# A change to a kernel

A Trainium2 kernel in raw Bass. Each change is traced through the code before it is run; then its result is given, and at the end why.

## The inputs

From the reference program:

~~~python
D_MODEL = 1024
BATCH = 1
SEQ = 512
DEPTH = 1
D_BRANCH = 512
N_BRANCHES = 3
EPS = 1e-6
GMLP_CHUNK = 128
GMLP_GROUPS = 4
GMLP_GDIM = D_BRANCH // GMLP_GROUPS
GLA_HEADS = 4
GLA_DK = D_BRANCH // 2 // GLA_HEADS
GLA_DV = D_BRANCH // GLA_HEADS
GLA_GATE_RANK = 16
GLA_GATE_TAU = 16.0
GLA_CHUNK = 64
DSA_HEADS = 4
DSA_HDIM = D_BRANCH // DSA_HEADS
DSA_IDX_HEADS = 4
DSA_IDX_DIM = 64
DSA_QBLOCK = 128
DSA_TOPK_MAX = 256
N_BUCKETS = 32
MAX_DISTANCE = 128
N_GROUPS = 4
EXPERTS_PER_GROUP = 4
N_EXPERTS = N_GROUPS * EXPERTS_PER_GROUP
D_EXPERT = 256
TOPK_IN_GROUP = 2
IN_SIZES = (
    D_BRANCH, D_BRANCH,
    GLA_HEADS * GLA_DK, GLA_HEADS * GLA_DK,
    GLA_HEADS * GLA_DV, GLA_HEADS * GLA_DV,
    GLA_GATE_RANK,
    DSA_HEADS * DSA_HDIM, DSA_HEADS * DSA_HDIM, DSA_HEADS * DSA_HDIM,
    DSA_IDX_HEADS * DSA_IDX_DIM, DSA_IDX_DIM, DSA_IDX_HEADS,
    N_BRANCHES * D_MODEL,
)
N_IN = sum(IN_SIZES)
N_META = 16
BLOCK_Q = 128
META_PAD = BLOCK_Q - N_META
def setup_inputs(seed=0):
    out = dict(first_inputs(seed))
    for name, value in second_inputs(seed + 1).items():
        if name != "x":
            out[name + "_2"] = value
    return out
def setup_inputs(seed=0):
    import zlib
    import numpy as np
    out = dict(_drawn_inputs(seed))
    spreads = {}
    factors = {'gmlp_ln_g': 4.503,
     'gmlp_ln_b': 22.964,
     'gmlp_b_s': 2.959,
     'gla_b_gate': 6.052,
     'gla_norm_g': 3.163,
     'dsa_qnorm_g': 8.0,
     'dsa_knorm_g': 8.0,
     'b_branch_gate': 4.775,
     'b_group': 51.369,
     'b_router': 44.499,
     'b_forget_2': 4.888,
     'g_ffn2_post_2': 3.684,
     'rel_bias': 4.629}
    for name, (base, spread) in spreads.items():
        noise = np.random.default_rng([zlib.crc32(name.encode()), seed]).standard_normal(out[name].shape)
        drawn = base * np.exp(spread * noise) if base else spread * noise
        out[name] = __import__('jax').numpy.asarray(drawn.astype(out[name].dtype))
    for name, factor in factors.items():
        out[name] = (out[name] * factor).astype(out[name].dtype)
    return out
~~~

## The kernel

This version passes the check below. Parts that the changes do not touch are left out, as marked.

~~~python
from contextlib import ExitStack
import numpy as np
import concourse.bass as bass
from concourse import mybir
F32 = mybir.dt.float32
F32R = mybir.dt.float32r
ALU = mybir.AluOpType
ACT = mybir.ActivationFunctionType
AX = mybir.AxisListType.X
P = 128
D = 1024
SQ_OWN = 3
KT = D // P
SEQ = 512
META = 16
TALL = SEQ + META
NTOK = SEQ // P
DB = 512
BT = DB // P
EPS = 1e-6
RING = 3
CH = 2048
# ... lines 23 to 33 left out
CHUNK = 64
# ... lines 35 to 39 left out
(Q2, K2, V2, F2, CB2, CC2, CI2, GA2, GC2) = np.cumsum([0, 512, 512, 512, 8, 512, 512, 512, 1024]).tolist()
# ... lines 41 to 50 left out
CONV_ROW = 48
# ... lines 52 to 57 left out
class PsumWalk:
# ... lines 59 to 61 left out
        self.more = 0
    def claim(self):
        if self.g >= SLOTS:
            self.eng.wait_ge(self.free[self.g % SLOTS], self.g // SLOTS + self.more)
# ... lines 66 to 69 left out
    def arrive(self):
        self.eng.wait_ge(self.ready[self.g % SLOTS], self.g // SLOTS + 1 + self.more)
        return self.g % SLOTS
    def release(self, ins):
        ins.then_inc(self.free[self.g % SLOTS], 1)
        self.g += 1
    def skip(self, n=1):
        self.g += n
    def wait_released(self, g):
        self.eng.wait_ge(self.free[g % SLOTS], g // SLOTS + 1 + self.more)
    def wait_made(self, g):
        self.eng.wait_ge(self.ready[g % SLOTS], g // SLOTS + 1 + self.more)
class Link:
    def __init__(self, eng, sem):
        self.eng, self.sem, self.n, self.more = eng, sem, 0, 0
    def mark(self, ins):
        self.n += 1
        ins.then_inc(self.sem, 1)
        return self.n
    def wait(self, n=None):
        self.eng.wait_ge(self.sem, (self.n if n is None else n) + self.more)
    def __call__(self, ins):
        self.mark(ins)
        self.wait()
# ... lines 94 to 97 left out
def build(nc, a, one_hot, out):
    with ExitStack() as ctx:
        BASE = 1280
        names = {}
        def at(name, off, shape, dt=F32):
            names[name] = off
            return nc.alloc_sbuf_tensor_at(name, [P] + list(shape), dt, offset=off)
        def sem(name):
            return ctx.enter_context(nc.semaphore(name))
        PS = ctx.enter_context(nc.psum_tensor("PS", [P, SLOTS, 2, 512], F32))
        B = BASE
        w_raw = at("w_raw", B, [RING, CH])
        w_lo = at("w_lo", B, [RING, CH], F32R); B += RING * CH * 4
        w_hi = at("w_hi", B, [RING, CH], F32R); B += RING * CH * 4
# ... lines 112 to 121 left out
        outside = at("outside", B, [P]); B += 512
        C1 = at("C1", B, [P]); B += 512
# ... lines 124 to 132 stand in the diff
        c_act = at("c_act", B, [KT]); B += 32
        iw = at("iw", B, [NTOK, 4]); B += 64
        b_fox = at("b_fox", B, [8]); B += 32
        relb = at("relb", B, [4]); B += 32
        eps = at("eps", B, [8]); B += 32
# ... lines 138 to 151 left out
        def ar(name, off, shape, dt=F32):
            assert off + int(np.prod(shape)) * 4 <= room, (name, off, room)
            return at(name, A0 + off, shape, dt)
# ... lines 155 to 203 left out
        kk = ar("kk", 12288, [2, SEQ])
        kkT = ar("kkT", 49152, [2, NTOK, P])
# ... lines 206 to 211 stand in the diff
        mt1 = ar("mt1", 73728, [2, SEQ])
        yacc = ar("yacc", 0, [KT, TALL])
# ... lines 214 to 218 left out
        TML = ar("TML", 16384, [NTOK, KT, P], F32R)
# ... lines 220 to 241 left out
        m_raw, m_lo, m_hi = [], [], []
        for x, off in enumerate([BASE + 16384 * q for q in range(3)] + [A0 + 81920, A0 + 49152, A0 + 16384]):
# ... lines 244 to 270 stand in the diff
        free = [sem(f"psum_free{s}") for s in range(SLOTS)]
        w_in_sem = [sem(f"chunk_landed{s}") for s in range(RING)]
        hi_done = sem("chunk_hi_done")
        split = sem("chunk_split")
        begun = sem("chunk_begun")
# ... lines 276 to 309 left out
        gla_act = sem("exp_done")
        exp_arg = sem("exp_argument_ready")
        negF_ready = sem("forget_sums_ready")
# ... lines 313 to 318 left out
        yh_ready = sem("y_hi_ready")
# ... lines 320 to 352 left out
        P1 = [("fm", D_IQ), ("tm", A_V), ("tm", A_V + 256), ("fm", A_U), ("fm", A_U + 256),
              ("tm", G_V), ("tm", G_V + 256), ("fm", G_Q), ("fm", G_K), ("fm", G_R), ("fm", G_R + 256),
              ("fm", D_Q), ("fm", D_Q + 256), ("fm", D_K), ("fm", D_K + 256), ("tm", D_V), ("tm", D_V + 256)]
# ... lines 356 to 358 left out
        MOD_PE = (1, 3, 5)
        MODS_AT = [2] + [1] * 14 + [0] * 2
# ... lines 361 to 371 stand in the diff
        block = ctx.enter_context(nc.Block())
        def mod_dve(n):
# ... lines 374 to 380 left out
        def _(sp):
            count = [0, 0]
# ... lines 383 to 389 stand in the diff
            def cols(name, c0):
                load(wk(name)[:, :, c0:c0 + 256], KT, 256)
            def load_mod(n):
                if 4 <= n < MOD1 and n - 4 not in MOD_PE:
                    sp.wait_ge(mod_used, mod_dve(n - 4) + 1)
                elif 4 <= n < MOD1:
                    g = MOD_TILE + n - 4
                    sp.wait_ge(ready[g % SLOTS], g // SLOTS + 1)
                elif n >= MOD1 + 2:
                    sp.wait_ge(mod_used, mod_dve(n - 2) + 1)
                dst, landed, _ = mod_slot(n)
                sp.dma_start(dst, wk("w_mod")[:, :, 256 * n:256 * n + 256]).then_inc(landed, 16)
            def row(name, r, n, tile, src=None):
                s = src if src is not None else a[name].rearrange("a (r n) -> (a r) n", n=P)
# ... lines 404 to 421 left out
            sp.dma_start(meta_sb[0:META, :], a["meta_tokens_2"]).then_inc(oh_in, 16)
# ... lines 423 to 433 left out
            sp.dma_start(b_fox[0:8, 0:1], a["b_forget_2"].rearrange("a h -> h a")).then_inc(small_in, 16)
# ... lines 435 to 453 left out
            sp.dma_start(ln_rows[:, 0, :], a["gmlp_ln_g"][0:1, :].to_broadcast([P, DB])).then_inc(gm_in, 16)
            sp.dma_start(ln_rows[:, 1, :], a["gmlp_ln_b"][0:1, :].to_broadcast([P, DB])).then_inc(gm_in, 16)
# ... lines 456 to 537 left out
        def _(pool):
# ... lines 539 to 541 left out
            pool.memset(eps[:, 0:1], EPS).then_inc(consts, 1)
            pool.memset(eps[:, 1:2], 1.0).then_inc(consts, 1)
            pool.wait_ge(consts, 5)
            pool.affine_select(out=ident[:, :], in_=ident[:, :], compare_op=ALU.not_equal, fill=1.0, base=0,
                               pattern=[[-1, P]], channel_multiplier=1).then_inc(consts, 1)
            pool.affine_select(out=tri[:, :], in_=ones[:, :], compare_op=ALU.is_ge, fill=0.0, base=0,
                               pattern=[[1, P]], channel_multiplier=-1).then_inc(consts, 1)
# ... lines 549 to 556 stand in the diff
            assert RING * (rounds + 1) == BEFORE_MOE
            with pool.Fori(0, rounds) as i:
                for s in range(RING):
                    split_chunk(RING + s, s, i)
# ... lines 561 to 565 left out
            rounds = (NCHUNK - BEFORE_MOE) // RING
            with pool.Fori(0, rounds) as i:
                for s in range(RING):
                    split_chunk(BEFORE_MOE + s, s, i)
            for c in range(BEFORE_MOE + RING * rounds, NCHUNK):
                split_chunk(c, c % RING)
        @block.tensor
        def _(pe):
            W = PsumWalk(pe, ready, free)
            mm = nc.tensor.matmul
            cur = {"c": 0, "more": 0}
            def begin_chunk():
                c = cur["c"]
# ... lines 579 to 584 stand in the diff
                if cur["fresh"]:
                    ins.then_inc(begun, 1)
                    cur["fresh"] = False
# ... lines 588 to 592 left out
                return ins
            def outs_of(s, T):
                return [(PS[:, s, b, 0:n], slice(c0, c0 + n)) for b, (c0, n) in enumerate(halves(T))]
# ... lines 596 to 602 stand in the diff
                        cs = slice(P * m, P * m + P)
                        if cur["h"] is not None and m == 0:
                            pe.wait_ge(hl_ready, cur["h"] + k + 1)
                        ins = three(outs_of(s, T), (hi[:, k, cs], lo[:, k, cs]), (rh(k), rl_(k)), k == 0, k == nk - 1)
# ... lines 607 to 609 left out
                cur["h"] = None
            def h_operands(t0_, T):
                return (lambda k: HH[:, k, t0_:t0_ + T]), (lambda k: HL[:, k, t0_:t0_ + T])
# ... lines 613 to 619 stand in the diff
                        for n, (l, r) in enumerate(((HH, hi), (HH, lo), (HL, hi))):
                            ins = product(PS[0:tn, s, 0, 0:256], l[:, k, t_0:t_0 + tn], r[:, k, :],
# ... lines 622 to 625 left out
            hcount = {"sq": 0, "sum": 0, "hl": 0, "hsq": 0, "mod": 0, "rs": 0}
            cur["h"] = None
# ... lines 628 to 649 left out
            def spread_root(T):
                hcount["rs"] += 1
                pe.wait_ge(rs_ready, hcount["rs"])
# ... lines 653 to 754 left out
            def head_norms(n):
# ... lines 756 to 764 left out
                pe.wait_ge(rs_ready, hcount["rs"])
# ... lines 766 to 846 left out
            def merge(n_br, yh, yl, t0_):
                rh_, rl_ = h_operands(t0_, SEQ)
                for mq in range(2):
                    c0, g0 = cur["c"], W.g
                    def body(n, n_static):
                        for _ in range(2):
                            fm_chunk(KT, 2, rh_, rl_, SEQ)
                        if n_static is not None:
                            if mq == 0 and n_static == 0:
                                ycount["yl"] += BT * n_br
                                pe.wait_ge(yl_ready, ycount["yl"])
                        fm_chunk(BT, 4, lambda k: yk(yh, n, k), lambda k: yk(yl, n, k), SEQ)
                    def yk(y, n, k):
                        if isinstance(n, int):
                            return y[:, BT * n + k, :]
                        return y[:, bass.ds(n * BT + k, 1), :].rearrange("p a n -> p (a n)")
                    body(0, 0)
                    with pe.Fori(0, n_br - 1) as i:
                        cur["c"], W.g = c0 + 3, g0 + 8
                        cur["more"], W.more = i * 3, i * 2
                        body(i + 1, None)
                    cur["c"], W.g = c0 + 3 * n_br, g0 + 8 * n_br
                    cur["more"], W.more = 0, 0
# ... lines 870 to 933 left out
            def gate_up_half(u, half):
# ... lines 935 to 945 left out
                lo = m_lo[x][:, :].rearrange("p (g k f) -> p g k f", g=2, k=4)
# ... lines 947 to 991 left out
            def swiglu(units, T, t0_):
# ... lines 993 to 997 left out
                def down(n, par, more=0):
                    pe.wait_ge(moe_act, base + n + 1 + more)
# ... lines 1000 to 1058 left out
            def fox_transposes(x):
                m, i = FOX[x]
                pe.wait_ge(pn2_ready, x + 1)
                for part in range(1 if i < NTOK - 1 else 2):
                    s = W.claim()
                    for e in range(2) if i < NTOK - 1 else (part,):
                        src = pr2[:, x % 3, e, :]
# ... lines 1066 to 1091 left out
            at_step = {"n": 0}
            def fox_step():
                n = at_step["n"]
                at_step["n"] += 1
                if n == 8:
                    for g in range(1, 5):
                        W.wait_released(W.g - g)
                if n < len(FOX):
                    fox_logits(*FOX[n])
                if 0 <= n - 2 < len(FOX):
                    fox_transposes(n - 2)
                if 0 <= n - 4 < len(FOX) and FOX[n - 4][1] % 2 == 1:
                    fox_values(n - 4)
            for n_p, (kind, c0) in enumerate(P2):
# ... lines 1106 to 1114 left out
                if n_p == FOX_FROM:
                    W.wait_released(W.g - 1)
                    pe.wait_ge(negF_ready, 1)
# ... lines 1118 to 1142 left out
        def _(act):
# ... lines 1144 to 1147 left out
            def ps(s, T=SEQ):
                return PS[:, s, 0, 0:T] if T <= 512 else PS[:, s, 0:2, 0:T // 2]
            def sv(ap, T):
                return ap if T <= 512 else ap.rearrange("p (b n) -> p b n", b=2)
# ... lines 1152 to 1158 left out
            def norm(T, src, shift=None, split=True, tiles=True):
                for k in range(KT):
# ... lines 1161 to 1165 left out
                    af(Hf[:, k, 0:T], src(k), ACT.Square).then_inc(sq_ready, 1)
# ... lines 1167 to 1170 left out
            def shift_and_split(T, shift=None):
                for k in range(KT):
# ... lines 1173 to 1179 left out
                    af(HH[:, k, 0:T], Hf[:, k, 0:T], ACT.Copy).then_inc(hh_ready, 1)
            hi = {"c": 0, "rounds": 0}
            def next_hi():
                c = hi["c"]
                if c >= NCHUNK:
                    return
                rounds = hi["rounds"]
                act.wait_ge(w_in_sem[c % RING], 16 * (c // RING + 1) + rounds * 16)
                if c >= RING:
                    act.wait_ge(begun, c - 1 + rounds * RING)
                af(w_hi[:, c % RING, :], w_raw[:, c % RING, :], ACT.Copy).then_inc(hi_done, 1)
                hi["c"] += 1
# ... lines 1192 to 1215 left out
            def tm(dst, c0, func=ACT.Copy):
                for t in range(NTOK):
                    evac(dst[:, t, c0:c0 + 256], func, src=lambda s: PS[:, s, 0, 0:256])
            def fm(dst, m0, func=ACT.Copy):
# ... lines 1220 to 1227 left out
            for n, (_, c0) in enumerate(P1):
                if n == n_p1 - 1:
                    evac(wsT[:, :, :], src=lambda s: PS[:, s, 0, :].rearrange("p (g t) -> p g t", g=4))
                    act.wait_ge(var_ready, 1)
                    af(rstd[:, :], mv[:, :, 1], ACT.Sqrt, bias=eps[:, 0:1]).then_inc(std_ready, 1)
# ... lines 1233 to 1286 left out
            L.wait()
            for j in range(2):
                L.mark(af((t0, t1)[j][:, :], (t0, t1)[j][:, :], ACT.Exp, scale=-1.0))
            L.wait()
            for j in range(2):
                af((t0, t1)[j][:, :], (t0, t1)[j][:, :], ACT.Ln, bias=eps[:, 1:2]).then_inc(gla_act, 1)
            seq = 0
            for j in range(2):
                for _ in range(7):
                    seq += 1
                    act.wait_ge(exp_arg, seq)
# ... lines 1298 to 1303 left out
                    af(bb, bb, ACT.Exp, scale=1.0 / 16).then_inc(gla_act, 1)
# ... lines 1305 to 1307 left out
            act.wait_ge(exp_arg, seq + 1)
            af(ebl[:, :, :], ebl[:, :, :], ACT.Exp, scale=1.0 / 16).then_inc(gla_act, 1)
            W.skip(7)
            for h in range(4):
                evac(og[:, h, :].rearrange("p (c b t) -> p b c t", b=2, t=CHUNK),
                     src=lambda s: PS[:, s, :, 0:SEQ // 2].rearrange("p b (c t) -> p b c t", t=CHUNK))
            head_norms(4)
            def merge(srcs, yh, sg_, n_br, bias):
                n_["ysrc"] += 1
                act.wait_ge(y_src, n_["ysrc"])
                for n, y in enumerate(srcs):
                    af(yh[:, n, :], y, ACT.Copy).then_inc(yh_ready, 1)
                for mq in range(2):
                    g0 = W.g
                    def body(n):
                        for m in range(4):
                            if m % 2 == 0:
                                next_hi()
                            if not (mq == 0 and isinstance(n, int)):
                                W.wait_released(g_base[0] - 4 + m)
                            k = {} if bias is None else {"bias": bias(n, 4 * mq + m)}
                            evac(sg_[:, m, :], ACT.Sigmoid, **k)
                        next_hi()
                        W.skip(4)
                    g_base = [g0]
                    c0 = hi["c"]
                    if mq == 0:
                        act.wait_ge(yl_ready, n_["yl"])
                    body(0)
                    with act.Fori(0, n_br - 1) as i:
                        W.g = g0 + 8
                        g_base[0] = g0 + 8
                        W.more = i * 2
                        hi["c"], hi["rounds"] = c0 + 3, i
                        body(i + 1)
                    W.more = 0
                    hi["c"], hi["rounds"] = c0 + 3 * n_br, 0
                    W.g = g0 + 8 * n_br
            def merged_split():
                n_["merged"] += 1
                act.wait_ge(merged_ready, n_["merged"])
                for k in range(KT):
                    af(HH[:, k, 0:SEQ], Hf[:, k, 0:SEQ], ACT.Copy).then_inc(hh_ready, 1)
# ... lines 1351 to 1364 left out
            for k in range(KT):
# ... lines 1366 to 1370 left out
                af(Hf[:, k, 0:SEQ], Hf[:, k, 0:SEQ], ACT.Identity, bias=modc[:, 24 + k:25 + k]).then_inc(h2_ready, 1)
            def expert_hi(c):
                x = c % M_SLOTS
                act.wait_ge(m_landed[x], 32 * (c // M_SLOTS + 1))
                af(m_hi[x][:, :], m_raw[x][:, :], ACT.Copy).then_inc(m_hi_done, 1)
            evac(rrow[0:20, :], src=lambda s: PS[0:20, s, 0, :])
            for t in range(NTOK):
# ... lines 1378 to 1381 left out
                af(TMH[:, t, :, :].rearrange("p k (m a) -> p m a k", a=16),
                   PS[:, s, :, :].rearrange("p b (m a k) -> p (b m) a k", a=16, k=KT), ACT.Copy).then_inc(tmh_ready, 1)
# ... lines 1384 to 1386 left out
            for k in range(KT):
# ... lines 1388 to 1391 left out
                act.sem_inc(xs_hi, 1)
                W.skip(1)
                if k == 1:
                    act.wait_ge(ex_ready, 1)
                    L(af(rt[:, 0, :, :], rt[:, 0, :, :], ACT.Exp))
                    af(rt[:, 15, :, 0:1], rt[:, 15, :, 0:1], ACT.Exp).then_inc(ex_done, 1)
            act.wait_ge(sched_ready, 1)
            def block_hi(blk):
                j = act.value_load(sched[0:1, 0, blk:blk + 1], min_val=0, max_val=NTOK - 1)
                af(XBH[:, blk % 2, :, :].rearrange("p k n -> p (k n)"),
                   XSH[:, bass.ds(j, 1), :, :].rearrange("p j k n -> p (j k n)"), ACT.Copy).then_inc(xb_hi, 1)
# ... lines 1403 to 1409 left out
            def act_rows(u):
# ... lines 1411 to 1413 left out
                af(m_aT[:, :, :].rearrange("p k n -> p (k n)"), PS[:, 1, u % 2, 0:256], ACT.Copy).then_inc(at_ready, 1)
# ... lines 1415 to 1418 left out
            for n in range(UNITS):
# ... lines 1420 to 1428 left out
                if n % N_GRP == 0 and n // N_GRP >= N_GRP:
                    sorted_y = n // N_GRP - N_GRP
                    act.wait_ge(y_added, sorted_y + N_GRP)
                    af(YSH[:, sorted_y, :], ysort[:, sorted_y, :], ACT.Copy).then_inc(ysh_ready, 1)
            act.wait_ge(y_added, BLOCKS)
            af(YSH[:, NTOK - 1, :], ysort[:, NTOK - 1, :], ACT.Copy).then_inc(ysh_ready, 1)
# ... lines 1435 to 1437 left out
            def swiglu(units, T, last=False):
# ... lines 1439 to 1453 left out
                with act.Fori(0, pairs) as i:
                    W.g, W.more = g0, i * 6
                    hi["c"], hi["rounds"] = c0, i * 2
                    for _ in range(2):
                        gates(True)
                        next_hi()
                        W.skip(KT)
                W.g, W.more = g0 + 24 * pairs, 0
                hi["c"], hi["rounds"] = c0 + 6 * pairs, 0
                for n in range(2 * pairs, units):
                    if n + 1 < units:
                        gates(True)
                    next_hi()
                    W.skip(KT)
            norm(TALL, every)
# ... lines 1469 to 1492 stand in the diff
                act.wait_ge(max_ready, x + 1)
                for e in range(2):
                    if e == 0 or i == NTOK - 1:
                        s = W.arrive()
                    src = PS[:, s, e, 0:n_all] if i < NTOK - 1 else PS[:, s, :, :].rearrange("p b n -> p (b n)")[:, 0:n_all]
                    c = 2 * x + e
                    ins = af(pr2[:, x % 3, e, 0:n_all], src, ACT.Exp, bias=nmax[:, c:c + 1], scale=0.125, accum_out=den[:, c:c + 1])
# ... lines 1500 to 1520 left out
            at_step = {"n": 0}
            def fox_step():
                n = at_step["n"]
                at_step["n"] += 1
                if n < len(FOX):
                    fox_exp(n)
                if 0 <= n - 2 < len(FOX):
                    fox_hi(n - 2)
                if 0 <= n - 4 < len(FOX) and FOX[n - 4][1] % 2 == 1:
                    fox_out(n - 4)
            for x, c0 in enumerate(KQV):
                next_hi()
                for t in range(2 if x % 3 < 2 else 5):
# ... lines 1534 to 1536 left out
                    if x % 3 == 0:
                        ins = af(sv(kh[:, m, :], TALL), ps(s, TALL), ACT.Copy)
                    elif x % 3 == 1:
                        ins = af(qh[:, m, :], ps(s), ACT.Copy)
                    else:
# ... lines 1542 to 1553 stand in the diff
            W.skip(8)
            norm(SEQ, y_real, split=False)
            norm(SEQ, real, tiles=False)
            swiglu(FF_UNITS, SEQ, last=True)
            norm(SEQ, y_real, split=False)
            for t in range(NTOK):
                for half in range(2):
                    s = W.arrive()
                    ins = af(o_tok[:, t, 512 * half:512 * half + 512], ps(s), ACT.Copy)
                    W.release(ins)
                    W.wait_released(W.g - 1)
                    act.sem_inc(o_ready, 1)
        @block.vector
        def _(dve):
# ... lines 1568 to 1570 left out
            tt, ts, stt = v_.tensor_tensor, v_.tensor_scalar, v_.scalar_tensor_tensor
            n_ = {"r": 0, "hh": 0, "mod": 0, "hn": 0, "sq": 0, "p": 0, "y": 0}
            def ps(s, T=SEQ):
                return PS[:, s, 0, 0:T] if T <= 512 else PS[:, s, 0:2, 0:T // 2]
            def sv(ap, T):
                return ap if T <= 512 else ap.rearrange("p (b n) -> p b n", b=2)
            def h_lo(T):
                for k in range(KT):
                    n_["hh"] += 1
                    dve.wait_ge(hh_ready, n_["hh"])
                    tt(HL[:, k, 0:T], Hf[:, k, 0:T], HH[:, k, 0:T].bitcast(F32), ALU.subtract).then_inc(hl_ready, 1)
# ... lines 1582 to 1598 left out
            def apply_rms(T, src, gain, post=None, split=True):
# ... lines 1600 to 1608 left out
                if post is not None:
                    L.wait()
                    W.wait_released(W.g - 1)
                    for k in range(KT):
                        n_["r"] += 1
                        tt(post(k), post(k), Hf[:, k, 0:T], ALU.add).then_inc(r_ready, 1)
# ... lines 1615 to 1617 left out
            def mod_products():
# ... lines 1619 to 1629 left out
                stt(o, raw[:, KT - 1, :], c_act[:, KT - 1:KT], o, ALU.mult, ALU.add).then_inc(macc_ready, 1)
                dve.wait_ge(macc_ready, d + 1)
                dve.sem_inc(mod_used, 1)
# ... lines 1633 to 1639 left out
            dve.sem_inc(cols_ready, 1)
# ... lines 1641 to 1647 left out
            dve.sem_inc(dist_ready, 1)
# ... lines 1649 to 1682 left out
            for n, (kind, _) in enumerate(P1):
# ... lines 1684 to 1686 left out
                if n == n_p1 - 1:
# ... lines 1688 to 1692 left out
                    L.wait()
# ... lines 1694 to 1704 left out
                    L.wait()
                    for t in range(NTOK):
                        L.mark(tt(v[:, t, :], v[:, t, :], ln_rows[:, 0, :], ALU.mult))
                    L.wait()
# ... lines 1709 to 1714 left out
                if n == 0:
                    for x in range(12):
# ... lines 1717 to 1720 left out
                        src = relu_s[:, x % 2, 0:w]
# ... lines 1722 to 1748 left out
            L.wait()
            dve.sem_inc(gmlp_done, 1)
            def head_norms(items):
                for x, (src, gain, before, after) in enumerate(items):
                    if before:
                        before()
                    tt(sqh[:, x, :], src, src, ALU.mult).then_inc(hsq_ready, 1)
# ... lines 1756 to 1768 left out
            def attention(combos, logits, pr, scale, width):
                N = len(combos)
                for n in range(N + 3):
                    if n < N:
# ... lines 1773 to 1775 left out
                        ts(nmax[:, c:c + 1], nmax[:, c:c + 1], -scale, None, ALU.mult).then_inc(lg_ready, 1)
                    if 0 <= n - 1 < N:
# ... lines 1778 to 1783 left out
                        ts(p, p, rden[:, c:c + 1], None, ALU.mult).then_inc(pn_ready, 1)
# ... lines 1785 to 1805 left out
            for j in range(2):
                W.skip(1)
                tj = (t0, t1)[j]
                dve.wait_ge(gla_act, j + 1)
# ... lines 1810 to 1813 left out
            L.wait()
            seq = 0
            tb = (t0, t1, t2)
            taken = []
            for j in range(2):
                Bj = Bc[:, j, :]
                for x in range(8):
                    if x < 7:
                        b = tb[(seq + x) % 3][:, :]
                        if seq + x >= 3:
                            L.wait(taken[seq + x - 3])
# ... lines 1825 to 1838 left out
                    if x >= 1:
                        y = x - 1
                        b = tb[(seq + y) % 3][:, :]
                        dve.wait_ge(gla_act, 2 + seq + y + 1)
# ... lines 1843 to 1856 left out
                L.wait()
                dve.sem_inc(gla_dve, 1)
# ... lines 1859 to 1864 left out
            dve.sem_inc(exp_arg, 1)
            dve.wait_ge(gla_act, 2 + seq + 1)
# ... lines 1867 to 1875 left out
            dve.sem_inc(gla_dve, 1)
# ... lines 1877 to 1881 left out
            L.wait()
            def merge(srcs, yh, yl, sg_, mt, n_br):
                dve.sem_inc(y_src, 1)
                for k in range(KT):
                    L.mark(v_.memset(Hf[:, k, 0:SEQ], 0.0))
                L.wait()
                for n, y in enumerate(srcs):
                    n_["y"] += 1
                    dve.wait_ge(yh_ready, n_["y"])
                    tt(yl[:, n, :], y, yh[:, n, :].bitcast(F32), ALU.subtract).then_inc(yl_ready, 1)
                for mq in range(2):
                    g0 = W.g
                    def body():
                        W.skip(4)
                        for m in range(4):
                            s = W.arrive()
                            W.wait_released(W.g - 4)
                            W.release(tt(mt[:, m % 2, :], ps(s), sg_[:, m, :], ALU.mult))
                            W.wait_released(W.g - 1)
                            h = Hf[:, 4 * mq + m, 0:SEQ]
                            L(tt(h, h, mt[:, m % 2, :], ALU.add))
                    body()
                    with dve.Fori(0, n_br - 1) as i:
                        W.g = g0 + 8
                        W.more, L.more = i * 2, i * 4
                        body()
                    W.g = g0 + 8 * n_br
                    W.more = L.more = 0
                    L.n += 4 * (n_br - 2)
                dve.sem_inc(merged_ready, 1)
                h_lo(SEQ)
# ... lines 1913 to 1922 left out
            dve.sem_inc(area_free, 1)
# ... lines 1924 to 1930 left out
            def rows_lo(t):
# ... lines 1932 to 1934 left out
                lo = TML[:, t, :, :].rearrange("p k (m a) -> p m a k", a=16)
# ... lines 1936 to 1956 left out
            dve.sem_inc(gsel_ready, 1)
# ... lines 1958 to 1969 left out
            for t in range(NTOK):
                ts(perm[:, t, :], iota[:, :], rt[:, 6, t, 0:1], None, ALU.is_equal).then_inc(perm_ready, 1)
# ... lines 1972 to 1988 left out
            dve.sem_inc(sched_ready, 1)
# ... lines 1990 to 1996 left out
            dve.sem_inc(ex_ready, 1)
            def expert_lo(n):
# ... lines 1999 to 2001 left out
                tt(m_lo[x][:, :], m_raw[x][:, :], m_hi[x][:, :].bitcast(F32), ALU.subtract).then_inc(m_lo_dve, 1)
            W.g = after_pos
            for k in range(KT):
# ... lines 2005 to 2009 left out
                dve.sem_inc(xs_lo, 1)
                if k == 0:
                    expert_lo(0)
                if k == 2:
# ... lines 2014 to 2025 left out
                    dve.sem_inc(cmb_ready, 1)
# ... lines 2027 to 2037 left out
            L.wait()
# ... lines 2039 to 2051 left out
            def add_block(blk):
                dve.wait_ge(m_used, chunk_c(N_GRP * blk + N_GRP - 1) + 1)
                y = ysort[:, bass.ds(blocks[blk], 1), :].rearrange("p j n -> p (j n)")
                tt(y, y, PS[:, 2 + blk % 2, :, :].rearrange("p b n -> p (b n)"), ALU.add).then_inc(y_added, 1)
            def sorted_lo(j):
                dve.wait_ge(ysh_ready, j + 1)
                tt(YSL[j][:, :], ysort[:, j, :], YSH[:, j, :].bitcast(F32), ALU.subtract).then_inc(ysl_ready, 1)
# ... lines 2059 to 2084 left out
            def swiglu(units, T):
                for k in range(KT):
                    L.mark(v_.memset(yacc[:, k, 0:T], 0.0))
                L.wait()
# ... lines 2089 to 2125 left out
            def c2(n):
                return lambda k: C2[:, 8 * n + k:8 * n + k + 1]
            L.mark(ts(gain1[:, :], C2[:, 8:16], 0.5, None, ALU.mult))
            L.mark(ts(gain2[:, :], C2[:, 40:48], 0.5, None, ALU.mult))
            L.wait()
            every = lambda k: R[:, k, 0:TALL]
            real = lambda k: R[:, k, META:TALL]
            norm(TALL, every, c2(0))
# ... lines 2134 to 2141 stand in the diff
            L.mark(v_.tensor_copy(outR[:, :], outside[:, :]))
# ... lines 2143 to 2172 stand in the diff
                n_all = META + P * (i + 1)
                top = nmax[:, 2 * x:2 * x + 2]
# ... lines 2175 to 2184 left out
                ts(top, top, -0.125, None, ALU.mult).then_inc(max_ready, 1)
# ... lines 2186 to 2194 left out
            def fox_lo(x, g):
# ... lines 2196 to 2199 left out
                for part in range(1 if i < NTOK - 1 else 2):
# ... lines 2201 to 2208 left out
                    else:
                        tt(PTl[hf_][:, part, :, q], PS[:, s, 0, :].rearrange("p (j q) -> p j q", q=P),
                           PTh[hf_][:, part, :, q].bitcast(F32), ALU.subtract)
                        ins = tt(PMl[0:META, hf_, part, q], PS[0:META, s, 1, 0:P], PMh[0:META, hf_, part, q].bitcast(F32), ALU.subtract)
# ... lines 2213 to 2215 left out
            at_step = {"n": 0}
            def fox_step():
                n = at_step["n"]
                at_step["n"] += 1
                if 0 <= n - 3 < len(FOX):
                    fox_lo(n - 3, t_at[n - 3])
                if n < len(FOX):
                    fox_max(n)
                if 0 <= n - 1 < len(FOX):
                    fox_scale(n - 1)
                if 0 <= n - 2 < len(FOX):
                    t_at[n - 2] = W.g
                    W.skip(1 if FOX[n - 2][1] < NTOK - 1 else 2)
                if 0 <= n - 4 < len(FOX) and FOX[n - 4][1] % 2 == 1:
                    W.skip(1)
            kqv = 0
            for x, c0 in enumerate(KQV):
                for t in range(2 if x % 3 < 2 else 5):
                    kqv += 1
# ... lines 2235 to 2237 left out
                    if x % 3 == 0:
                        ins = tt(sv(kl[:, m, :], TALL), ps(s, TALL), sv(kh[:, m, :].bitcast(F32), TALL), ALU.subtract)
                    elif x % 3 == 1:
                        ins = tt(ql[:, m, :], ps(s), qh[:, m, :].bitcast(F32), ALU.subtract)
                    else:
# ... lines 2243 to 2254 stand in the diff
            for b in range(1, 5):
                W.wait_released(W.g - b)
# ... lines 2257 to 2260 left out
            dve.sem_inc(r_done, 1)
# ... lines 2262 to 2285 left out
~~~

## The check

Each version is built for the chip and then run in the instruction-level simulator with its race detector on. The run must end, and the outputs must be finite and agree with the reference within bounds. A version can fail by a data race, a semaphore race, a deadlock, NaN or inf, wrong values, a read of memory that it has not written, or a refusal by the build. The simulator fills memory that was never written with NaN and refuses most reads of bytes that still belong to an earlier tile.

## Change 1, to the kernel above

~~~diff
--- before.py
+++ after.py
@@ -124,9 +124,6 @@
         C2 = at("C2", B, [P]); B += 512
         modc = at("modc", B, [48]); B += 192
         w_route = at("w_route", B, [KT, 20]); B += 640
-        identR = at("identR", B, [P], F32R); B += 512
-        outR = at("outR", B, [P], F32R); B += 512
-        selF = at("selF", B, [8], F32R); B += 32
         w_forget = at("w_forget", B, [KT, 8]); B += 256
         w_gate2 = at("w_gate2", B, [256]); B += 1024
         rs = at("rs", B, [TALL]); B += TALL * 4
@@ -206,6 +203,7 @@
         attT = ar("attT", 53248, [4, NTOK, CHUNK])
         og = ar("og", 57344, [4, SEQ])
         Sall = ar("Sall", 16384, [8, 2, P])
+        w_lo1 = ar("w_lo1", 77824, [RING, CH], F32R)
         YH = ar("YH", 8192, [12, SEQ], F32R)
         YL = ar("YL", 49152, [12, SEQ], F32R)
         sg1 = ar("sg1", 0, [4, SEQ])
@@ -244,27 +242,30 @@
             m_raw.append(at(f"m_raw{x}", off, [CH]))
             m_lo.append(at(f"m_lo{x}", off, [CH], F32R))
             m_hi.append(at(f"m_hi{x}", off + 8192, [CH], F32R))
-        yc2 = ar("yc2", 0, [4, SEQ])
-        ya2 = ar("ya2", 8192, [4, SEQ])
-        kh = ar("kh", 16384, [4, TALL], F32R)
-        kl = ar("kl", 24832, [4, TALL], F32R)
-        qh = ar("qh", 33280, [4, SEQ], F32R)
-        ql = ar("ql", 41472, [4, SEQ], F32R)
-        vh = ar("vh", 49664, [5, DB], F32R)
-        vl = ar("vl", 59904, [5, DB], F32R)
-        PTh = [ar("PT0h", 70144, [2, 2, 256], F32R), ar("PT1h", 78336, [2, 4, 256], F32R)]
-        PTl = [ar("PT0l", 74240, [2, 2, 256], F32R), ar("PT1l", 86528, [2, 4, 256], F32R)]
-        PMl = ar("PMl", 94720, [2, 2, 256], F32R)
+        pc = ar("pc", 0, [4, TALL])
+        ya2 = ar("ya2", 8448, [4, SEQ])
+        kh = ar("kh", 16640, [4, TALL], F32R)
+        kl = ar("kl", 25088, [4, TALL], F32R)
+        qh = ar("qh", 33536, [4, SEQ], F32R)
+        ql = ar("ql", 41728, [4, SEQ], F32R)
+        vh = ar("vh", 49920, [5, DB], F32R)
+        vl = ar("vl", 60160, [5, DB], F32R)
+        PTh = [ar("PT0h", 70400, [2, 2, 256], F32R), ar("PT1h", 78592, [2, 4, 256], F32R)]
+        PTl = [ar("PT0l", 74496, [2, 2, 256], F32R), ar("PT1l", 86784, [2, 4, 256], F32R)]
+        PMl = ar("PMl", 94976, [2, 2, 256], F32R)
+        ytmp = ar("ytmp", 99072, [SEQ])
+        identR = ar("identR", 101120, [P], F32R)
+        outR = ar("outR", 101632, [P], F32R)
+        selF = ar("selF", 102144, [8], F32R)
         pr2 = hf("pr2", 0, [3, 2, TALL])
         PMh = hf("PMh", 12672, [2, 2, 256], F32R)
-        FS = ar("FS", 98816, [TALL], F32R)
-        negF = ar("negF", 78336, [TALL])
-        fz = ar("fz", 80448, [2, TALL])
-        pc = ar("pc", 86528, [4, TALL])
-        YH2 = ar("YH2", 16384, [8, SEQ], F32R)
-        YL2 = ar("YL2", 32768, [8, SEQ], F32R)
-        sg2 = ar("sg2", 49664, [4, SEQ])
-        mt2 = ar("mt2", 57856, [2, SEQ])
+        FS = at("FS", names["rs"], [TALL], F32R)
+        fz = ar("fz", 78592, [2, TALL])
+        negF = ar("negF", 82816, [TALL])
+        YH2 = ar("YH2", 16640, [8, SEQ], F32R)
+        YL2 = ar("YL2", 33024, [8, SEQ], F32R)
+        sg2 = ar("sg2", 49920, [4, SEQ])
+        mt2 = ar("mt2", 58112, [2, SEQ])
         o_tok = ar("o_tok", 0, [NTOK, D])
         dist_dram = nc.dram_tensor("dist_dram", (4, 640), F32, kind="Internal").ap()
         ready = [sem(f"psum_ready{s}") for s in range(SLOTS)]
@@ -361,11 +362,10 @@
         SMALL_TILE = 24
         n_p1, n_m1, n_wo = len(P1), 18, 4
         n_ff, n_p2, n_m2 = 3 * FF_UNITS, 12, 12
-        P2 = [("fm", CC2), ("fm", CC2 + 256), ("fm", CI2), ("fm", CI2 + 256), ("fm", CB2), ("fm", CB2 + 256),
-              ("fm", K2), ("fm", Q2), ("tm", V2), ("fm", K2 + 256), ("fm", Q2 + 256), ("tm", V2 + 256)]
-        KQV = [c0 for _, c0 in P2[6:]]
-        FOX_FROM = 9
-        FORGET_AT = 2
+        P2 = [("fm", K2), ("fm", Q2), ("tm", V2), ("fm", K2 + 256), ("fm", Q2 + 256), ("tm", V2 + 256),
+              ("fm", CC2), ("fm", CC2 + 256), ("fm", CI2), ("fm", CI2 + 256), ("fm", CB2), ("fm", CB2 + 256)]
+        KQV = [c0 for _, c0 in P2[:6]]
+        FORGET_AT, FOX_FROM = 1, 3
         FOX = [(m, i) for m in range(4) for i in range(NTOK)]
         NCHUNK = n_p1 + n_m1 + n_wo + n_ff + n_p2 + n_m2 + n_wo + n_ff
         BEFORE_MOE = n_p1 + n_m1 + n_wo
@@ -383,7 +383,10 @@
             def load(src, shape_k, n, more=0):
                 c = count[0]
                 if c >= RING:
-                    sp.wait_ge(begun, c - RING + 2 + more)
+                    if c < BEFORE_MOE:
+                        sp.wait_ge(split, c - RING + 1 + more)
+                    else:
+                        sp.wait_ge(begun, c - RING + 2 + more)
                 dst = w_raw[:, c % RING, :].rearrange("p (k n) -> p k n", k=shape_k)
                 sp.dma_start(dst, src).then_inc(w_in_sem[c % RING], 16)
                 count[0] += 1
@@ -549,8 +552,9 @@
             pool.affine_select(out=outside[:, :], in_=outside[:, :], compare_op=ALU.is_ge, fill=OUTSIDE, base=0,
                                pattern=[[-1, P]], channel_multiplier=1).then_inc(consts, 1)
             def split_chunk(c, s, more=0):
+                lo = w_lo1 if c < BEFORE_MOE else w_lo
                 pool.wait_ge(hi_done, c + 1 + more * RING)
-                pool.tensor_tensor(w_lo[:, s, :], w_raw[:, s, :], w_hi[:, s, :].bitcast(F32), ALU.subtract).then_inc(split, 1)
+                pool.tensor_tensor(lo[:, s, :], w_raw[:, s, :], w_hi[:, s, :].bitcast(F32), ALU.subtract).then_inc(split, 1)
             for c in range(RING):
                 split_chunk(c, c)
             rounds = (BEFORE_MOE - RING) // RING
@@ -579,6 +583,7 @@
                 pe.wait_ge(split, c + 1 + cur["more"])
                 cur["c"] += 1
                 cur["fresh"] = True
+                cur["lo"] = w_lo1 if c < BEFORE_MOE else w_lo
                 return c % RING
             def product(o, l, r, **k):
                 ins = mm(o, l, r, **k)
@@ -596,7 +601,7 @@
             def fm_chunk(nk, mt, rh, rl_, T, after=None):
                 s_w = begin_chunk()
                 hi = w_hi[:, s_w, :].rearrange("p (k n) -> p k n", k=nk)
-                lo = w_lo[:, s_w, :].rearrange("p (k n) -> p k n", k=nk)
+                lo = cur["lo"][:, s_w, :].rearrange("p (k n) -> p k n", k=nk)
                 for m in range(mt):
                     s = W.claim()
                     for k in range(nk):
@@ -613,7 +618,7 @@
             def tm_chunk(tiles, after=None):
                 s_w = begin_chunk()
                 hi = w_hi[:, s_w, :].rearrange("p (k n) -> p k n", k=KT)
-                lo = w_lo[:, s_w, :].rearrange("p (k n) -> p k n", k=KT)
+                lo = cur["lo"][:, s_w, :].rearrange("p (k n) -> p k n", k=KT)
                 for t_0, tn in tiles:
                     s = W.claim()
                     for k in range(KT):
@@ -1469,24 +1474,14 @@
             swiglu(FF_UNITS, TALL)
             norm(TALL, lambda k: yacc[:, k, 0:TALL], split=False)
             norm(TALL, every, tiles=False)
-            for m in range(4):
-                if m % 2 == 0:
-                    next_hi()
+            def forget():
                 s = W.arrive()
-                W.release(af(sv(pc[:, m, :], TALL), ps(s, TALL), ACT.Copy))
-            s = W.arrive()
-            W.release(af(fz[0:8, 0, :].rearrange("p (b n) -> p b n", b=2), PS[0:8, s, 0:2, 0:TALL // 2], ACT.Identity,
-                         bias=b_fox[0:8, 0:1]))
-            W.wait_released(W.g - 1)
-            L(af(fz[0:8, 1, :], fz[0:8, 0, :], ACT.Abs))
-            L(af(fz[0:8, 1, :], fz[0:8, 1, :], ACT.Exp, scale=-1.0))
-            af(fz[0:8, 1, :], fz[0:8, 1, :], ACT.Ln, bias=eps[0:8, 1:2]).then_inc(gla_act, 1)
-            for _ in range(2):
-                next_hi()
-                W.skip(2)
-            for _ in range(2):
-                next_hi()
-                W.skip(2)
+                W.release(af(fz[0:8, 0, :].rearrange("p (b n) -> p b n", b=2), PS[0:8, s, 0:2, 0:TALL // 2], ACT.Identity,
+                             bias=b_fox[0:8, 0:1]))
+                W.wait_released(W.g - 1)
+                L(af(fz[0:8, 1, :], fz[0:8, 0, :], ACT.Abs))
+                L(af(fz[0:8, 1, :], fz[0:8, 1, :], ACT.Exp, scale=-1.0))
+                af(fz[0:8, 1, :], fz[0:8, 1, :], ACT.Ln, bias=eps[0:8, 1:2]).then_inc(gla_act, 1)
             def fox_exp(x):
                 m, i = FOX[x]
                 n_all = META + P * (i + 1)
@@ -1542,12 +1537,23 @@
                         n, vc = P if t < 4 else META, c0 - V2
                         ins = af(vh[0:n, t, vc:vc + 256], PS[0:n, s, 0, 0:256], ACT.Copy)
                     ins.then_inc(kqv_hi, 1)
-                    if x >= 3:
+                    if x >= FOX_FROM:
                         fox_step()
+                if x == 0:
+                    forget()
+            for m in range(12):
+                if m % 2 == 0:
+                    next_hi()
+                if m < 4:
+                    s = W.arrive()
+                    W.release(af(sv(pc[:, m, :], TALL), ps(s, TALL), ACT.Copy))
+                else:
+                    W.skip(1)
+                fox_step()
             while at_step["n"] < len(FOX) + 4:
                 fox_step()
             n_["yl"] += 8
-            merge([ya2[:, k, :] for k in range(4)] + [yc2[:, k, :] for k in range(4)], YH2, sg2, 2, None)
+            merge([ya2[:, k, :] for k in range(4)] + [pc[:, k, META:TALL] for k in range(4)], YH2, sg2, 2, None)
             merged_split()
             for _ in range(4):
                 next_hi()
@@ -2134,8 +2140,6 @@
             swiglu(FF_UNITS, TALL)
             norm(TALL, lambda k: yacc[:, k, 0:TALL], lambda k: gain1[:, k:k + 1], post=every)
             norm(TALL, every, c2(2))
-            W.skip(4)
-            W.skip(1)
             L.mark(ts(FS[:, :], ones[:, 0:1].to_broadcast([P, TALL]), 0.0, None, ALU.mult))
             L.mark(ts(selF[:, :], ones[:, 0:8], 0.0, None, ALU.mult))
             L.mark(v_.tensor_copy(identR[:, :], ident[:, :]))
@@ -2143,30 +2147,18 @@
             L.wait()
             for b in range(4):
                 L.mark(v_.tensor_copy(selF[32 * b:32 * b + 8, :], ident[32 * b:32 * b + 8, 32 * b:32 * b + 8]))
-            dve.wait_ge(gla_act, 2 + seq + 1 + 1)
-            L(stt(fz[0:8, 1, :], fz[0:8, 0, :], 0.0, fz[0:8, 1, :], ALU.min, ALU.subtract))
-            L(v_.memset(fz[0:8, 0, :], 1.0))
-            L(v_.tensor_tensor_scan(negF[0:8, :], fz[0:8, 0, :], fz[0:8, 1, :], 0.0, ALU.mult, ALU.subtract))
-            L(ts(negF[0:8, :], negF[0:8, :], float(8), None, ALU.mult))
-            L.mark(v_.tensor_copy(FS[0:8, :], negF[0:8, :]))
-            L(v_.tensor_copy(FS[64:72, :], negF[0:8, :]))
-            L.mark(tt(FS[32:40, :], negF[0:8, :], FS[0:8, :].bitcast(F32), ALU.subtract))
-            L(tt(FS[96:104, :], negF[0:8, :], FS[0:8, :].bitcast(F32), ALU.subtract))
-            dve.sem_inc(negF_ready, 1)
-            for m in range(4):
-                s = W.arrive()
-                W.wait_released(W.g - 5)
-                W.release(tt(sv(pc[:, m, :], TALL), ps(s, TALL), sv(pc[:, m, :], TALL), ALU.mult))
-                W.wait_released(W.g - 1)
-                for j in range(3):
-                    src, w = pc[:, m, META - 2 + j:META - 2 + j + SEQ], C2[:, CONV_ROW + 4 * j + m:CONV_ROW + 4 * j + m + 1]
-                    if j == 0:
-                        L(ts(yc2[:, m, :], src, w, None, ALU.mult))
-                    else:
-                        L(stt(yc2[:, m, :], src, w, yc2[:, m, :], ALU.mult, ALU.add))
-            for m in range(4):
-                s = W.arrive()
-                W.release(tt(yc2[:, m, :], ps(s), yc2[:, m, :], ALU.mult))
+            L.wait()
+            def forget_sums():
+                dve.wait_ge(gla_act, 2 + seq + 1 + 1)
+                L(stt(fz[0:8, 1, :], fz[0:8, 0, :], 0.0, fz[0:8, 1, :], ALU.min, ALU.subtract))
+                L(v_.memset(fz[0:8, 0, :], 1.0))
+                L(v_.tensor_tensor_scan(negF[0:8, :], fz[0:8, 0, :], fz[0:8, 1, :], 0.0, ALU.mult, ALU.subtract))
+                L(ts(negF[0:8, :], negF[0:8, :], float(8), None, ALU.mult))
+                L.mark(v_.tensor_copy(FS[0:8, :], negF[0:8, :]))
+                L(v_.tensor_copy(FS[64:72, :], negF[0:8, :]))
+                L.mark(tt(FS[32:40, :], negF[0:8, :], FS[0:8, :].bitcast(F32), ALU.subtract))
+                L(tt(FS[96:104, :], negF[0:8, :], FS[0:8, :].bitcast(F32), ALU.subtract))
+                dve.sem_inc(negF_ready, 1)
             logit_groups, fox_parts = {}, {"n": 0}
             def fox_max(x):
                 m, i = FOX[x]
@@ -2243,12 +2235,35 @@
                         n, vc = P if t < 4 else META, c0 - V2
                         ins = tt(vl[0:n, t, vc:vc + 256], PS[0:n, s, 0, 0:256], vh[0:n, t, vc:vc + 256].bitcast(F32), ALU.subtract)
                     W.release(ins)
-                    if x >= 3:
+                    if x >= FOX_FROM:
                         fox_step()
+                if x == 0:
+                    W.skip(1)
+                if x == 1:
+                    forget_sums()
+            cc_group = []
+            for m in range(12):
+                t = m % 4
+                if m < 4:
+                    cc_group.append(W.g)
+                    W.skip(1)
+                elif m < 8:
+                    s = W.arrive()
+                    W.wait_released(cc_group[t])
+                    W.release(tt(sv(pc[:, t, :], TALL), ps(s, TALL), sv(pc[:, t, :], TALL), ALU.mult))
+                    W.wait_released(W.g - 1)
+                    w = [C2[:, CONV_ROW + 4 * j + t:CONV_ROW + 4 * j + t + 1] for j in range(3)]
+                    L(ts(ytmp[:, :], pc[:, t, META - 2:META - 2 + SEQ], w[0], None, ALU.mult))
+                    L(stt(ytmp[:, :], pc[:, t, META - 1:META - 1 + SEQ], w[1], ytmp[:, :], ALU.mult, ALU.add))
+                    L(stt(pc[:, t, META:TALL], pc[:, t, META:TALL], w[2], ytmp[:, :], ALU.mult, ALU.add))
+                else:
+                    s = W.arrive()
+                    W.release(tt(pc[:, t, META:TALL], ps(s), pc[:, t, META:TALL], ALU.mult))
+                fox_step()
             while at_step["n"] < len(FOX) + 4:
                 fox_step()
             W.wait_released(W.g - 1)
-            merge([ya2[:, k, :] for k in range(4)] + [yc2[:, k, :] for k in range(4)], YH2, YL2, sg2, mt2, 2)
+            merge([ya2[:, k, :] for k in range(4)] + [pc[:, k, META:TALL] for k in range(4)], YH2, YL2, sg2, mt2, 2)
             for m in range(KT):
                 s = W.arrive()
                 W.release(v_.tensor_copy(yacc[:, m, 0:SEQ], ps(s)))
~~~

### Trace

**1. The hunks in order.**
- identR, outR and selF leave the permanent space (1056 bytes).
- A new `w_lo1` sits at A0+77824, 3·2048·4 = 24576 bytes, ending at 102400.
- The layer-2 layout shifts by 256 bytes. `yc2` is dropped and `pc` moves to 0. `ytmp`, identR, outR and selF go to 99072..102176, and `FS` now lies on `rs`.
- P2 puts K, Q, V first. `FORGET_AT, FOX_FROM = 1, 3`.
- SP `load` waits on `split` for c < BEFORE_MOE, otherwise on `begun`.
- Pool and PE select `w_lo1` or `w_lo`.
- ACT: `forget()` after x == 0, then 12 convolution tiles, each with a `fox_step`.
- DVE: `forget_sums()` after x == 1, then the same 12 tiles, with the convolution in place in `pc`. Both merges take `pc[:, k, META:TALL]`.

**2. Weight ring, chunks below 39.** `w_raw` and `w_lo` share an offset, since B does not advance between them. BEFORE_MOE = 17+18+4 = 39. Can SP overwrite a live `w_raw` slot? Load c=3 waits `split` ≥ 1. That is Pool's subtract of chunk 0, which itself waited `hi_done` ≥ 1, so both readers of raw slot 0 are finished. At c=20 the wait is split ≥ 18 (chunk 17), and at c=38 split ≥ 36 (chunk 35). PE now reads `w_lo1`, so raw has no third reader.

**3. Reuse of `w_lo1` and `w_hi`.** Pool writes `w_lo1` slot 0 for c=3 after hi_done ≥ 4. ACT made that after `begun` ≥ 2, which means the first matmul of chunk 1 has completed. TensorE matmuls complete in program order, as the Trainium skill's tensor engine page says, so chunk 0 has been read. In the Pool loop with i=11, s=2, the chunk is 3+2+33 = 38 and it waits hi_done ≥ 39, while the static c = 5 selects `w_lo1`. PE merge trips use a static c0+3 below 39, so both sides agree. At c=39 Pool's static BEFORE_MOE+s picks `w_lo`, and PE picks `w_lo` from c=39 on.

**4. What `w_lo1` overlays.** mt1 ends at 73728+4096 = 77824 and YL at 73728, so both clear it. Expert slot 3 at A0+81920 overlaps it. The SP wait before loading that slot and the DVE lines before `area_free` are left out, as are most layer-1 buffers and the value of `room`. No fault can be shown there.

**5. Layer-2 layout.** pc 0..8448, ya2 ..16640, kh ..25088, kl ..33536, qh ..41728, ql ..49920, vh ..60160, vl ..70400, PT0h ..74496, PT0l ..78592, PT1h ..86784, PT1l ..94976, PMl ..99072, ytmp ..101120, identR ..101632, outR ..102144, selF ..102176. Nothing overlaps. fz 78592..82816 and negF ..84928 lie under PT1h, but their last DVE use precedes `negF_ready`, on which PE waits before any fox logits.

**6. `FS` on `rs`.** The first write follows DVE's `norm(TALL, every, c2(2))`, and the reads are fox logits. The next root belongs to a norm after the merge. The new `L.wait()` covers the selF copies. In `forget_sums`, the L after the FS[64:72] copy also counts the marked FS[0:8] copy, so the two subtracts read finished data.

**7. The forget group.** ACT arrives at it after the two K tiles, and DVE does `W.skip(1)` at x == 0. DVE waits for `gla_act` after x == 1, and ACT reaches `forget()` without needing anything from that point. No cycle. The PE issue lines are left out; FORGET_AT = 1 matches a group after chunk 0, as 2 matched one after four tiles.

**8. Group counts.** Steps during x = 3, 4, 5 number 2+2+5 = 9, so n = 0..8. The twelve tiles give n = 9..20. `len(FOX)+4` is 20, so the `while` loops add nothing and n = 20 is empty. Tiles 0..3 are released by ACT and skipped by DVE, and tiles 4..11 the reverse. Each group is released once.

**9. Can PE stall on slots (SLOTS = 4, two banks each)?** Around n ≡ 1 mod 4 the groups run L0, T0, M, L, T, T', V, M'. T' needs T0, which DVE's `fox_lo` releases first in that step. V needs M and M' needs L. Around n ≡ 3 they run L2, T2, M, L, L', T, V: T needs T2, again released by the first action of DVE's step. DVE's wait on `cc_group[t]` concerns an ACT release eight or so groups back. It drains.

**10. Convolution.** ytmp = w0·pc[14:526], then adds w1·pc[15:527], and then pc[16:528] = w2·pc[16:528]+ytmp. Every step is an `L(...)` with a wait, and the last has identical input and output patterns. Values match the removed j loop. The product with CB follows each column's last L.

**11. The handover to merge.** DVE keeps `W.wait_released(W.g - 1)` in front of merge. Which group is that now? The removed version ended in the bare `while`, whose last group is the value group of n = 19 (FOX[15], i = 3). ACT's `fox_out` consumes that group, while DVE only skips it. Now n = 19 is run after tile m = 10, and tile m = 11 follows. The tail is M8, T, T', V17, M9, M10, V19, M11. W.g - 1 is therefore M11, which DVE itself releases with the CB product.

**12. Does anything else order V19's evacuation?** M11 claims the slot four groups back, V17, so only V17's release is implied. M11 being ready proves PE finished V19's matmuls, but not that ACT has stored head 3 of `ya2`. DVE then does `sem_inc(y_src, 1)` and its memsets, none of which waits on ACT's V19 release. ACT after n = 19 runs `W.skip(1)`, an empty step, `act.wait_ge(y_src, ...)`, and then `af(yh[:, n, :], y, ACT.Copy)` with `ya2[:, 3, :]` at n = 3. Its own `fox_out` write of those bytes has no semaphore between. The engine's FIFO gives start order. The Trainium skill's vector engine page reports same-engine reads after writes going stale without a semaphore, a ScalarE accumulator case included, so FIFO does not close this.

**13. Could an unseen line close it?** The body of `fox_out` is left out. Nothing printed shows an own-release wait there, and the wait before merge had covered exactly this write. DVE's later read of ya2[3] depends on `yh_ready`, which follows the racing copy.

**14. Weighing.** The ring, layout, slot walk and convolution hold as printed. The fault met first is the unordered ACT write and ACT read of `ya2` head 3, because the one-group-back wait now names tile M11 instead of the value group. Finite and probably correct numbers would result, but the race detector should report the pair. Remaining doubt lies in `fox_out`'s unseen lines. The forecast is a data race.

Verdict before the run: it fails with a data race (chance of passing: 27 in 100).

### Result

The version failed with a data race.

~~~text
RaceCondition: Single-core race (core 0)
READ(ya2_191) without proper synchronization with prior op WRITE(ya2_191) which is Activation instruction #648, but this READ is only synchronized with Activation instructions through #646.
Prior Instruction I-11385 : ACT Activation wait:S[psum_ready2]>=124 out=[dt.float32@ya2_191_set+1792:[[2048, 64], [1, 256]]] in=[dt.float32@PS_set+2048:[[4096, 64], [1, 256]], 0, 1, 0] func=ActivationFunctionType.Copy 
Current Instruction I-11391 : ACT Activation out=[dt.float32r@YH2_212_set+1536:[[4096, 128], [1, 512]]] in=[dt.float32@ya2_191_set+1536:[[2048, 128], [1, 512]], 0, 1, 0] func=ActivationFunctionType.Copy  update:S[y_hi_ready]++1
~~~

## Trying a fix

Steps 11 and 12 found this fault. I-11385 (#648) is ACT's last value evacuation: ready[2] ≥ 124 means group 494, while M11 is 495. I-11391 copies `ya2` head 3 to `YH2`. DVE must await both releases before `y_src`.

~~~diff
--- before.py
+++ after.py
@@ -2264,4 +2264,5 @@
                 fox_step()
             W.wait_released(W.g - 1)
+            W.wait_released(W.g - 2)
             merge([ya2[:, k, :] for k in range(4)] + [pc[:, k, META:TALL] for k in range(4)], YH2, YL2, sg2, mt2, 2)
             for m in range(KT):
~~~

`W.g - 2` is group 494, whose release follows ACT's last `ya2` write. DVE then raises `y_src`, so ACT's copies come after it. The kept wait covers M11's write of `pc`. The next release on slot 2 is in ACT's merge, after `y_src`, so the count cannot race, and ACT releases 494 without needing DVE. The overlays used after the merge have not been run and could hide a second fault, but their offsets look consistent. Chance of passing: 88 in 100.

The patched version passed the check.

The pass confirms that waiting for group 494 before `y_src` cures the race with the order needed; the patched version was not run on a chip. DVE's memsets give up their overlap with ACT's last value evacuation. "DVE must await" is too strong for group 494: an ACT wait for that release before its copies would serve. "Without needing DVE" is false: group 494's claim awaits 490, which DVE releases. What holds is that ACT's release of 494 needs nothing that DVE does after the new wait. The try's "`ya2` head 3" is row 3 of `ya2`.

## Why change 1 failed

The deciding rule is the one behind the message: on ACT, a read after the engine's own write needs a wait that covers the write or an explicit drain. Before the change the last fox step ended the sequence, so the wait before `merge` named ACT's value group, and `y_src` carried that order back to ACT.

The Trainium skill's vector engine page reports stale same-engine reads, but says one intervening DVE op removes them. Here ACT copies three other rows first, so harm on a chip is unclear and not run.

The trace in hindsight. The forecast was right, and steps 11 and 12 decided it: the tail M8, T, T', V17, M9, M10, V19, M11 recounts correctly. Step 12 calls row 3 of `ya2` head 3, which is a wrong name: there are eight forget rows for four values of m, and the message's write covers 64 partitions, so a row holds two heads. The argument is unaffected. Step 9 is false in "eight or so groups back": from tile m to tile m+4 there are 4 tile, 5 logit, 5 transpose and 2 value groups, which is 16. Its conclusion is unaffected. Step 13 rested on the left-out body of `fox_out`; the message settles that nothing there ordered the write. Steps 4 and 7 also leaned on left-out lines, and the patched version's pass supports them in the simulator only. The trace named no second fault, and the patched version's run showed none.

To carry over. When work is interleaved behind the last group of a sequence, recompute which group a relative wait such as `W.g - 1` names, and check that every buffer the next stage reads still has its last writer, on the same engine too, covered by some wait.
